# A change to a kernel

A Trainium2 kernel in Tile. Each change is traced through the code before it is run; then its result is given, and at the end why.

## The inputs

From the reference program:

~~~python
D_MODEL = 1024
BATCH = 1
SEQ = 512
DEPTH = 1
N_META = 16
D_FF = 2816
RET_HEADS = 4
RET_DK = 256
RET_DV = 512
RET_CHUNK = 128
ATT_HEADS = 8
ATT_DH = 128
IDX_HEADS = 8
IDX_DH = 64
TOPK_MAX = 256
DSA_QBLOCK = 32
ROPE_THETA = 10000.0
EPS = 1e-6
RET_QK = RET_HEADS * RET_DK
RET_V = RET_HEADS * RET_DV
ATT_W = ATT_HEADS * ATT_DH
IDX_Q = IDX_HEADS * IDX_DH
IN_SPLITS = (RET_QK, RET_QK, RET_V, RET_V, ATT_W, ATT_W, ATT_W, IDX_Q, IDX_DH, IDX_HEADS, D_MODEL, D_MODEL)
D_IN = sum(IN_SPLITS)
kernel_name = 'hybrid_retention_dsa_macaron'
_drawn_inputs = setup_inputs
def setup_inputs(seed: int = 0) -> dict:
    key = jax.random.key(seed)
    ks = jax.random.split(key, 16)
    f32 = jnp.float32
    def dense(k, fan_in, fan_out):
        return jax.random.normal(k, (DEPTH, fan_in, fan_out), f32) * fan_in ** -0.5
    def gain(k, shape):
        return 1.0 + 0.02 * jax.random.normal(k, shape, f32)
    return {
        'x': jax.random.normal(ks[0], (BATCH, SEQ, D_MODEL), f32),
        'meta_tokens': jax.random.normal(ks[1], (N_META, D_MODEL), f32),
        'ffn1_norm': gain(ks[2], (DEPTH, D_MODEL)),
        'ffn1_w_gate': dense(ks[3], D_MODEL, D_FF),
        'ffn1_w_up': dense(ks[4], D_MODEL, D_FF),
        'ffn1_w_down': dense(ks[5], D_FF, D_MODEL),
        'mix_norm': gain(ks[6], (DEPTH, D_MODEL)),
        'w_in': dense(ks[7], D_MODEL, D_IN),
        'w_ret_out': dense(ks[8], RET_V, D_MODEL),
        'w_att_out': dense(ks[9], ATT_W, D_MODEL),
        'w_mix_out': dense(ks[10], D_MODEL, D_MODEL),
        'ffn2_norm': gain(ks[11], (DEPTH, D_MODEL)),
        'ffn2_w_gate': dense(ks[12], D_MODEL, D_FF),
        'ffn2_w_up': dense(ks[13], D_MODEL, D_FF),
        'ffn2_w_down': dense(ks[14], D_FF, D_MODEL),
        'final_norm': gain(ks[15], (D_MODEL,)),
    }
def setup_inputs(seed=0):
    import zlib
    import numpy as np
    out = dict(_drawn_inputs(seed))
    spreads = {}
    factors = {'ffn1_norm': 5.001, 'mix_norm': 3.563, 'ffn2_norm': 7.467, 'final_norm': 2.86}
    for name, (base, spread) in spreads.items():
        noise = np.random.default_rng([zlib.crc32(name.encode()), seed]).standard_normal(out[name].shape)
        drawn = base * np.exp(spread * noise) if base else spread * noise
        out[name] = __import__('jax').numpy.asarray(drawn.astype(out[name].dtype))
    for name, factor in factors.items():
        out[name] = (out[name] * factor).astype(out[name].dtype)
    return out
~~~

## The kernel

This version passes the check below. Parts that the changes do not touch are left out, as marked.

~~~python
import math
from contextlib import ExitStack
import numpy as np
import concourse.bass as bass
import concourse.tile as tile
from concourse import mybir
from concourse.masks import make_identity
from concourse._compat import with_exitstack
F32 = mybir.dt.float32
F32R = mybir.dt.float32r
AF = mybir.ActivationFunctionType
ALU = mybir.AluOpType
PSUM = bass.MemoryType.PSUM
DRAM = bass.MemoryType.DRAM
P = 128
D = 1024
KD = D // P
S = 512
NM = 16
# ... lines 20 to 37 left out
OFF_RQ, OFF_RK, OFF_RV, OFF_RG = 0, 1024, 2048, 4096
OFF_AQ, OFF_AK, OFF_AV = 6144, 7168, 8192
OFF_IQ, OFF_IK, OFF_GR, OFF_GA = 9216, 9728, 9800, 10824
KQ = [0, 112, 240, 256, 496]
UB = 240
# ... lines 43 to 68 left out
def kernel_body(ctx: ExitStack, tc: tile.TileContext, x, meta, g1, wg1, wu1, wd1, gm,
# ... lines 70 to 77 left out
    def pool(name, bufs=1, space=None, side=None):
# ... lines 79 to 104 left out
        raw = wpool.tile([P, 2048], F32, tag="raw", name="raw", bufs=2)
# ... lines 106 to 143 left out
    def new_x(k, at=0):
# ... lines 145 to 169 left out
    def sum_columns(f, col, n=S):
        ends = [min(b * P, n - P) for b in range(-(-n // P))]
# ... lines 172 to 234 left out
    UNITS = ((0, 2), (2, 4), (6, 4), (10, 4), (14, 4), (18, 4))
# ... lines 236 to 269 left out
    def transfers(rate):
        share["due"] += rate
        while share["due"] >= 1:
            share["due"] -= 1
            do = next(sums_left, None)
# ... lines 275 to 277 left out
            tc.add_manual_dep(do().ins, last.name, mybir.DependencyInfo(mybir.DependencyClass.Sync, mybir.DependencyReason.DATA), reason="pace")
# ... lines 279 to 290 left out
    def steps_through(steps, lead=lambda i: 2, rate=lambda i: 0.0):
        ws, at = {}, {"upper": 2, "lower": 2}
# ... lines 293 to 326 left out
    class Sevens:
# ... lines 328 to 331 left out
        def wsum(self):
            return self.sums.tile([P, 4 * self.n], F32, tag="wsum", name="wsum", bufs=2)
# ... lines 334 to 337 left out
        def bank(self, name):
            return self.banks.tile([P, S], F32, tag="bank", name=name)
# ... lines 340 to 344 left out
        def hidden(self, f, src, which=(0, 1)):
            hid = self.hid
            if f not in hid:
                h, l = (self.hidp.tile([P, 2, self.width], F32R, tag=f"h{c}{f // 2 % 3}", name=f"h{c}")[:, :, : self.n]
                        for c in "hl")
                for i in range(2):
                    hid[f + i] = (h[:, i, :], l[:, i, :])
                hid[f, 2] = (h, l)
            return in_two(src, *(hid[f, 2] if len(which) == 2 else hid[f + which[0]]))
# ... lines 354 to 390 left out
        def seven(self, src_w, f, take, soon=False):
# ... lines 392 to 484 left out
    if True:
# ... lines 486 to 489 left out
        banks = sts.enter_context(pool("stps", 4, PSUM))
# ... lines 491 to 495 left out
        def bank(name):
            return banks.tile([P, S], F32, tag="bank", name=name)
# ... lines 498 to 512 left out
        half = (slice(0, D // 2), slice(D // 2, D))
# ... lines 514 to 524 left out
        first_raw = [wpool.tile([P, 2048], F32, tag="raw", name="raw", bufs=2)[:, : KD * P]
                     .rearrange("p (k c) -> p k c", k=KD) for _ in range(2)]
# ... lines 527 to 575 left out
        tp.update(pool=st_pool, bufs=3)
        new_ident2(fp)
        gap(fp, GAP1 - P // 2 - 16)
        sums = fp.tile([P, 5], F32, tag="sums", name="sums")
# ... lines 580 to 679 left out
        tp.update(pool=nrms.enter_context(pool("nrm", 1, side="right")), bufs=3)
# ... lines 681 to 754 left out
        steps = down(0, 4, keep_sums)
# ... lines 756 to 884 left out
        def rope_ops(at, cols):
# ... lines 886 to 889 left out
            return [lambda: tt(t1, a, cs, ALU.mult), lambda: tt(t2, b, sn, ALU.mult),
                    lambda: tt(t1, t1, t2, ALU.subtract), lambda: tt(t2, a, sn, ALU.mult),
                    lambda: split(t1, *at[0]), lambda: tt(t1, b, cs, ALU.mult),
                    lambda: tt(t2, t2, t1, ALU.add), lambda: split(t2, *at[1])]
        def rope_beside(at, cols):
            ops = []
            def do(i, j):
                if i == 0:
                    ops.extend(rope_ops(at, cols))
                for op in ops[i:j]:
                    op()
            return {2: lambda: do(0, 2), 8: lambda: do(2, 4), 10: lambda: do(4, 5), 12: lambda: do(5, 7), 13: lambda: do(7, 8)}
# ... lines 902 to 905 left out
        class Values:
            PRODUCTS = [("11", "B11", "X"), ("12", "B21", "Z"), ("s2", "T2", "X"), ("s1", "T1", "Y"),
                        ("21", "T3", "X"), ("12", "B22", "Y"), ("22", "T4", "X")]
# ... lines 909 to 916 left out
            def sums(self, n, j):
                q = self.q
                if n == 1 and j == 0:
                    q["s1"], q["s2"] = place("s1"), place("s2")
                a11, a12, a21, a22, s1_, s2_ = (q[i][:, j : j + 2] for i in ("11", "12", "21", "22", "s1", "s2"))
                if n == 1:
                    nc.vector.tensor_tensor(s1_, a21, a22, ALU.add)
                    nc.vector.tensor_tensor(s2_, s1_, a11, ALU.subtract)
                elif n == 3:
                    nc.vector.tensor_tensor(a21, a11, a21, ALU.subtract)
                else:
                    nc.vector.tensor_tensor(a12, a12, s2_, ALU.subtract)
# ... lines 929 to 933 left out
            def leave(self, i, half, r):
                nc.gpsimd.dma_start(vst[2 * self.u + i, :, :, 2 * half : 2 * half + 2, :].rearrange("p c b d -> p c (b d)"),
# ... lines 936 to 953 left out
            def take(self, bank_, r):
                v = self.by_columns(r)
                nc.vector.tensor_tensor(v, self.by_tokens(self.d[bank_ + "w"]), v, ALU.add)
            def steps(self, nxt, beside):
# ... lines 958 to 960 left out
                def step(i):
                    n, name, bank_ = self.PRODUCTS[i // 2]
                    j, onto = i % 2 * 2, i // 2 in (2, 4, 5, 6)
                    def pre():
                        if i in early_sums:
                            self.sums(*early_sums[i])
                    def run(w, lower):
# ... lines 968 to 991 left out
                        if i == 9:
                            self.take("X", d[7])
                            self.leave(1, 1, d[7])
                        if i == 11:
                            self.take("Y", d[5])
# ... lines 997 to 1003 left out
                        if nxt and i in after:
                            nxt.load(after[i])
# ... lines 1006 to 1019 left out
        units = [Values(0, OFF_RV), Values(1, OFF_RV + 2 * S), Values(2, OFF_AV)]
        steps += [early_step(i) for i in range(len(early))]
        steps += units[0].steps(units[1], meanwhile) + [gate_step(OFF_GR, 0)]
        steps += units[1].steps(units[2], rope_beside(ret_k, slice(0, T))) + [gate_step(OFF_GR + P, 1)]
        steps += units[2].steps(None, rope_beside(ret_q, REAL))
# ... lines 1025 to 1034 left out
        with tc.manual_schedule(engines=BUSY):
            pr = s1.spare("l", "pr")
            nc.vector.tensor_tensor(pr[:, 0, :], halves(psus[0])[1], st[0], ALU.mult)
            lower = s1.hidden(2, pr[:, 0, :], (0,))
# ... lines 1039 to 1043 left out
            lower = s1.hidden(2, pr[:, 1, :], (1,))
# ... lines 1045 to 1048 left out
            s1.banks = bankst.enter_context(pool("f1banks", 8, PSUM))
# ... lines 1050 to 1079 left out
    def rope_swap(ps, cos, sin, half, n, eng=nc.gpsimd):
        a, b = tmp(), tmp()
        av, bv = a[:, :n], b[:, :n]
        for r in range(0, P, 2 * half):
            lo, hi = slice(r, r + half), slice(r + half, r + 2 * half)
# ... lines 1085 to 1090 left out
    def index_steps():
# ... lines 1092 to 1097 left out
        for j in (3, 2, 1):
            n = P * (j + 1)
            m = S // n
            for h0 in range(0, IH, 2 * m):
                qs = slice((j - 1) * P, j * P)
                banks = [sm_tile("pssc") for _ in range(2)]
                for g in range(m):
                    for r, ps in enumerate(banks):
# ... lines 1106 to 1108 left out
                rels = [tmp() for _ in banks]
                for rel, ps in zip(rels, banks):
# ... lines 1111 to 1133 left out
    def tails(p, n):
        tp.update(v=stacked(p, "vtail", S), p=stacked(p, "ptail", n))
    def split_values(raw, parts, apart=False):
        src, (hi, lo) = raw[:, 2:4], (p[:, 2:4, :] for p in parts)
        split(raw[:, :2], *(p[:, :2, :] for p in parts))
        nc.scalar.activation(hi, src, AF.Copy)
        late = lambda: nc.vector.tensor_tensor(lo, src, hi.bitcast(F32), ALU.subtract)
        if apart:
            return late, split_values_of(parts)
        late()
        return split_values_of(parts)
    def split_values_of(parts):
        return [(parts[0][:, c, :], parts[1][:, c, :], tp["v"][:TR, c * P : (c + 1) * P]) for c in range(4)]
# ... lines 1147 to 1150 left out
    def split_rows(src, t, order):
        nc.scalar.activation(t[:NM], src, AF.Copy)
        at = [32 * i for i in range(1, 3) if order[i] == "h"][0]
        nc.scalar.activation(t[at : at + NM], src, AF.Copy)
        at = 32 * order.index("l")
        nc.vector.tensor_tensor(t[at : at + NM], src, t[:NM].bitcast(F32), ALU.subtract)
# ... lines 1157 to 1173 left out
    if True:
        TT = nc.vector.tensor_tensor
        heads = [dict(t=[], sg=[], o=[]) for _ in range(RH)]
# ... lines 1177 to 1185 left out
            heads[0]["raw"] = [rt.tile([P, S], F32, tag="to", name="vraw", bufs=4) for _ in range(4)]
# ... lines 1187 to 1197 left out
        def index_queries(i):
            late = slice(P, S)
            a, b = ia[:, :, :NL], ib[:, :, :NL]
            if i < 2:
                t, tb = ((a, cosi), (b, sini))[i]
                TT(t, t, tb[:, late].unsqueeze(1).to_broadcast([P, 4, NL]), ALU.mult)
            elif i == 2:
                TT(a, a, b, ALU.add)
                for r, own, far in sides_of:
                    nc.scalar.activation(iqx[own, r::2, :], a[own], AF.Copy)
            else:
                for r, own, far in sides_of:
                    TT(iqx[far, r::2, :], a[own], iqx[own, r::2, :].bitcast(F32), ALU.subtract)
        def index_keys(i):
            a, b = ka[:64, :S], kb_[:64, :S]
            if i == 0:
                TT(a, a, cosi[:64], ALU.mult)
                TT(b, b, sini[:64], ALU.mult)
            elif i == 1:
                TT(a, a, b, ALU.add)
                for r in (0, 64):
                    nc.scalar.activation(ikh[r : r + 64], a, AF.Copy)
            else:
                for r in (0, 64):
                    TT(ikl[r : r + 64], a, ikh[r : r + 64].bitcast(F32), ALU.subtract)
# ... lines 1223 to 1225 left out
        def values_in(h):
            if not vr.get("parts"):
                vr["parts"] = [rt.tile([P, 4, S], F32R, tag=f"vo{i}", name="vo") for i in range(2)]
            parts, raw = vr["parts"], heads[h]["raw"]
            if h == 0:
                lows = [in_two(raw[c], *(p[:, c, :] for p in parts)) for c in range(4)]
            else:
                lows = [in_two(raw[:, c : c + 2], *(p[:, c : c + 2, :] for p in parts)) for c in (0, 2)]
            heads[h]["vs"] = [(parts[0][:, c, :], parts[1][:, c, :], tp["v"][:TR, c * P : (c + 1) * P]) for c in range(4)]
            for low in lows:
                low()
        def rope_pieces(pa, pb, cs, sn, n, at):
            def new(a, b):
                t = tmp()[:, :n]
                TT(t, a, b, ALU.mult)
# ... lines 1241 to 1245 left out
            TT(a, a, b, ALU.subtract)
            low = in_two(a, *at[0])
# ... lines 1248 to 1252 left out
            low()
            TT(a, a, b, ALU.add)
            low = in_two(a, *at[1])
            yield
            low()
# ... lines 1258 to 1261 left out
        def decayed(h):
            rq, rk, u = ret_q, ret_k, heads[h]["u"]
            prob, low = [], lambda: None
            pss = []
            for kb in range(5):
# ... lines 1267 to 1275 left out
                u0 = UB + NM + KQ[kb] - kb * P
                TT(t[:kn, :n], ps[:kn, :n], u[:kn, u0 : u0 + n], ALU.mult)
                low()
                if kb < 4:
                    ph = rt.tile([P, wide(n)], F32R, tag=f"ph{kb}", name="ph")[:, :n]
                    pl = rt.tile([P, wide(n)], F32R, tag=f"pl{kb}", name="pl")[:, :n]
                    low = in_two(t[:, :n], ph, pl)
# ... lines 1283 to 1293 left out
        def weigh(h, c):
# ... lines 1295 to 1300 left out
            TT(t, ps, d["sg"][c], ALU.mult)
# ... lines 1302 to 1333 left out
        def normed_parts(h, c):
            d = heads[h]
            TT(d["t"][c], d["t"][c], d["rn"], ALU.mult)
            o = tuple(p[:, c, :] for p in vr["parts"])
            d["o"].append(o)
            return in_two(d["t"][c], *o)
        def two_normed_parts(h, c):
            lows = [normed_parts(h, c + i) for i in range(2)]
            for low in lows:
                low()
        raws = {}
        def tiles(key, src, c0, n, nk=KD, width=P):
# ... lines 1346 to 1358 left out
        def proj(name, sl, between, behind):
            def run(w, lower):
                if sl is None:
# ... lines 1362 to 1369 left out
        def steps_of(tiles_, runs):
            return [(*t, r, 0) for t, r in zip(tiles_, runs)]
        THREE = ((2, pair), (4, pair), (7, pair))
        def gates_of(h):
# ... lines 1374 to 1388 left out
            def behind_2(ps):
# ... lines 1390 to 1393 left out
                elif h == 1:
# ... lines 1395 to 1397 left out
            def behind_3(ps):
# ... lines 1399 to 1403 left out
                    picks["steps"] = select_steps()
                elif h == 1:
# ... lines 1406 to 1412 left out
            sums, spread = (6, lambda: norm_sums(p)), (4, lambda: norm_all(p))
            inside = [()] * 4
            if h == 1:
                inside = [((2, pair), (4, pair), sums), ((1, pair), spread, (6, pair)), ((4, pair), (7, pair)),
                          ((4, pair),)]
            elif h:
                inside = [(sums,), ((4, lambda: pick(1)), (7, lambda: norm_all(p))), ((2, lambda: two_normed_parts(p, 2)),), ()]
            runs = [proj("psrg", REAL, i, b) for i, b in zip(inside, (behind_0, behind_1, behind_2, behind_3))]
# ... lines 1421 to 1472 left out
        def outputs(h, beside):
            def step(i):
                def run(w, lower):
                    if h == 0 and i == 0:
                        ixs.close()
                        ap = mx["acc"] = accs.enter_context(pool("acc", 1, side="right"))
                        acc_r.extend(ap.tile([P, S], F32, tag=f"accr{c}", name=f"accr{c}") for c in range(KD))
# ... lines 1480 to 1490 left out
                    for j in range(2):
# ... lines 1492 to 1500 left out
                        else:
                            TT(a, ps, a, ALU.add)
# ... lines 1503 to 1569 left out
        tp.update(pool=rt, bufs=4)
# ... lines 1571 to 1578 left out
        assert next(sums_left, None) is None
        raw = vr["raw"]
# ... lines 1581 to 1598 left out
    with pool("ao") as ao:
        vo = [ao.tile([P, AH, S], F32R, tag=f"vo{i}", name="vo") for i in range(2)]
        ao_parts = [(vo[0][:, c, :], vo[1][:, c, :]) for c in range(AH)]
        with pool("at") as at:
            tp.update(pool=at, bufs=4)
# ... lines 1604 to 1630 left out
            def proj_k():
                w = ck.next()
                parts, ps = halves(mm_tile("psak"))
                mm3(parts, w, xs, KD)
# ... lines 1635 to 1682 left out
            def turned_parts():
                parts = []
                for kb, q0 in enumerate(Q0):
                    ph, pl = part_tiles(kb, S - q0)
                    split(land[kb], ph, pl)
                    parts.append((ph, pl))
                split_rows(land[4], tp["p"][:, :NM], "hlh")
                return parts
            def weigh_turned(h, parts, v):
                ps = mm_tile("psao")[:, :S]
                for kb, q0 in enumerate(Q0):
                    vh, vl = (part[:, kb * P : (kb + 1) * P] for part in v[:2])
                    ph, pl = (part.rearrange("p (a c) -> p a c", a=4) for part in parts[kb])
                    o = ps.rearrange("p (a c) -> p a c", a=4)[:, :, q0 // 4 :]
                    if q0 == 0:
                        (ph, pl), o = parts[kb], ps
# ... lines 1699 to 1701 left out
                split(*(t.rearrange(f"p ({o}) -> p a j c", a=4, j=4) for o, t in zip(("a j c", "j a c", "j a c"), (ps, *ao_parts[h]))))
            def transpose_p():
                parts = []
                for kb in range(4):
# ... lines 1706 to 1715 left out
                    parts.append((ph, pl))
                return parts
            def weigh_v(h, parts, v):
                ps = mm_tile("psao")[:, :S]
                weighted(ps, v, parts)
                split(ps, *ao_parts[h])
            def wide_gate(tile=None):
                if gr.at < gr.n:
                    gate_acc(KD - gr.n + gr.at, gate(gr, at, wide=tile is None))
# ... lines 1725 to 1744 left out
            for h in range(AH):
# ... lines 1746 to 1752 left out
                elif h:
# ... lines 1754 to 1759 left out
                if pend is not None:
# ... lines 1761 to 1791 left out
        steps = []
# ... lines 1793 to 1796 left out
        with pool("ou") as ou:
            tp.update(pool=ou, bufs=3)
# ... lines 1799 to 1828 left out
    TT, STT = nc.vector.tensor_tensor, nc.vector.scalar_tensor_tensor
    xn = [hidp.tile([P, 4, S], F32, tag=f"h{c}", name="xn") for c in "hl"]
    one, two = slice(0, S // 2), slice(S // 2, S)
    late, f2, fin = [], {}, {}
    def catch_up():
        now, late[:] = late[:], []
        for do in now:
            do()
    def to_tokens(c, hc):
        half, j = divmod(c, 4)
        for g in range(2):
            t = hTok[2 * half + g]
            nc.vector.transpose(t.rearrange("p (b j i) -> p b j i", j=4, i=32)[:, :, j, :],
                                hc[:, g * 2 * P : (g + 1) * 2 * P].rearrange("p (b i) -> p b i", i=32))
            if j == 3:
                for a in range(4):
                    nc.gpsimd.dma_start(hx[g * 2 * P : (g + 1) * 2 * P, half, a].rearrange("(b q) e -> q b e", q=32),
# ... lines 1846 to 1852 left out
    ring, waiting = {}, []
    def new_place(name):
        return places.tile([P, 4, S], F32, tag="w", name=name, bufs=4)
    def next_place():
        if waiting:
            u, n = waiting.pop(0)
            u.load(n)
    class Rows:
        ORDER = [("11", "B11", "X"), ("12", "B21", "Z"), ("b", "T2", "X"), ("a", "T1", "Y"),
                 ("c", "T3", "X"), ("d", "B22", "Y"), ("22", "T4", "X")]
        SETS = {"B11": ("m", 0), "B21": ("m", 1), "T1": ("m", 2), "T2": ("m", 3), "B22": ("e", 0), "T3": ("e", 1), "T4": ("m", 0)}
# ... lines 1864 to 1866 left out
        def early_places(self):
            q = self.q
            q["11"], q["a"], q["21"], q["12"] = (new_place(f"w{n}") for n in ("11", "a", "21", "12"))
            q["22"] = places.tile([P, 4, S], F32, tag="e", name="w22")
            q["b"], q["c"], q["d"] = q["11"], q["21"], q["12"]
        def load(self, n):
            t = self.q[n] if self.early else self.q.setdefault(n, new_place(f"w{n}"))
# ... lines 1874 to 1880 left out
        def wsum(self, n, j):
            o, a, b = {"a": ("a", "21", "22"), "b": ("b", "a", "11"), "c": ("c", "11", "21"), "d": ("d", "12", "b")}[n]
            TT(*(self.q[t][:, j : j + 2] for t in (o, a, b)), ALU.add)
        def tokens(self, name, k, t):
# ... lines 1885 to 1887 left out
            return [p[:, (name == "B22") * 2 * P :][:, ts] for p in xs(k + 4 * (name[1] == "2"))]
# ... lines 1889 to 1897 left out
        def add(self, c, bank):
            TT(self.room[c], self.d[bank], self.room[c], ALU.add)
        def silu(self, c, half):
            t = self.room[c]
            for i in range(2):
                nc.scalar.activation(t[:, i], t[:, i], AF.Silu, scale=rcol[:, 2 * half + i : 2 * half + i + 1])
        def gated(self, c, up, gate, half):
            for i in range(2):
                STT(self.room[c][:, i], up[:, i], nrcol[:, 2 * half + i : 2 * half + i + 1], gate[:, i], ALU.mult, ALU.mult)
        def turn(self, c, to, half):
            src = self.room[c]
            cross = f2["rooms"].tile([P, 1024], F32, tag=f"r{to}", name="cross")[:, : 2 * self.n].rearrange("p (b c t) -> p b c t", t=2, c=32)
# ... lines 1910 to 1917 stand in the diff
            t = f2["rooms"].tile([P, 1024], F32, tag=f"r{land}", name="land")[:, : 2 * self.n].rearrange("p (k e) -> p k e", k=self.nf)
            self.d["land", half] = t
            nc.sync.dma_start(t, d.rearrange("(k p) a e -> p k (a e)", p=P))
        def new_hidden(self, make):
            self.hid = [make(c) for c in "hl"]
        def hidden(self, half):
            sl = slice(half * 2 * P, (half + 1) * 2 * P)
            views = [t.rearrange(o, t=2) for t, o in zip((self.d.pop(("land", half)), *(h[:, : self.nf, sl] for h in self.hid)),
                                                         ("p k (q t) -> p k t q", "p k (t q) -> p k t q", "p k (t q) -> p k t q"))]
            return in_two(*views)
        def stationary(self, k, b):
            return [h[:, k, b * P : (b + 1) * P] for h in self.hid]
        def turned_sums(self):
            lands = [self.d.pop(("land", half)) for half in range(2)]
            (b11, b21), (b12, b22) = ((t[:, :2], t[:, 2:]) for t in lands)
            m = [hidp.tile([P, 4, S], F32R, tag=f"h{c}", name=f"h{c}") for c in "hl"]
            e = places.tile([P, 4, S], F32R, tag="e", name="he")
            self.sets = {"m": m, "e": (e[:, :2], e[:, 2:])}
            t3 = f2["rooms"].tile([P, 1024], F32, tag="rB", name="t3")[:, :S].rearrange("p (k e) -> p k e", k=2)
            def parts(src, name, n=1):
                where, at = self.SETS[name]
# ... lines 1939 to 1957 stand in the diff
            return [p[:, at, c : c + P] for p in self.sets[where]]
        def down_load(self, t, n):
            if n in "abcd":
                src = dnsum[self.i, n]
            else:
                r0, c0 = (self.f0 + (int(n[1]) - 1) * 2) * P, (int(n[0]) - 1) * S
                src = wd2[r0 : r0 + 2 * P, c0 : c0 + S]
            nc.sync.dma_start(t, src.rearrange("(k p) c -> p k c", p=P))
# ... lines 1966 to 1978 stand in the diff
                            o = home[2 * half + t, c]
                            STT(o, d[bank_][:, t], by, o, ALU.mult, ALU.add)
                def run(w, lower):
                    if not onto:
                        d[bank_] = f2["ps"].tile([P, 1024], F32, tag=("d1", "d0")[bank_ == "X"], name="psd").rearrange("p (t c) -> p t c", t=2)
                    ps = d[bank_]
                    for t in range(2):
                        for k in range(2):
                            h, l = self.of_set(name, k, t)
                            for m, (a, b) in enumerate(((h, w[0]), (h, w[1]), (l, w[0]))):
                                nc.tensor.matmul(ps[:, t], a, b[:, k, :], start=not onto and k + m == 0,
                                                 stop=k == 1 and m == 2, skip_group_check=onto)
                        if t == 0:
                            lower()
                            catch_up()
                    late.append(take)
                    for do in posts.get(i, ()):
                        do()
                return (pre, lambda: d[i], run, 0)
            return [step(i) for i in range(7)]
        def steps(self, posts):
            def step(i):
                n, name, bank_ = self.ORDER[i // 2]
                j, onto = i % 2 * 2, bank_ in [p[2] for p in self.ORDER[: i // 2]]
                def run(w, lower):
# ... lines 2004 to 2015 left out
                    for do in posts.get(i, ()):
                        do()
                return (lambda: None, lambda: self.q[n][:, j : j + 2], run, 0)
            return [step(i) for i in range(14)]
    class Plain(Rows):
        def steps(self, posts):
            d = {}
            def step(i):
                def pre():
                    if i % 2 == 0:
                        t = d[i] = wpool.tile([P, 2048], F32, tag="raw", name="raw", bufs=2).rearrange("p (k c) -> p k c", k=4)
# ... lines 2027 to 2029 left out
                def run(w, lower):
                    if i == 0:
                        enter()
                        self.banks = new_down(("d0", "d1"))
                    for b in range(4):
                        for k in range(2):
                            xh, xl = xs(2 * i + k)
                            for m, (a, v) in enumerate(((xh, w[0]), (xl, w[0]), (xh, w[1]))):
                                nc.tensor.matmul(self.banks[b], a[:, b * P : (b + 1) * P], v[:, k, :],
# ... lines 2039 to 2042 left out
                    for do in posts.get(i, ()):
                        do()
                return (pre, lambda: d[i // 2 * 2][:, i % 2 * 2 : i % 2 * 2 + 2], run, 0)
            return [step(i) for i in range(4)]
        def gates(self):
            t = f2["rooms"].tile([P, 1024], F32, tag="rA", name="st").rearrange("p (t c) -> p t c", t=4)
            self.room["A"] = t
            for b in range(4):
                nc.scalar.activation(t[:, b], self.banks[b][:, : self.n], AF.Silu, scale=rcol[:, b : b + 1])
        def turned(self):
# ... lines 2053 to 2055 left out
            for half in range(2):
                for i in range(2):
                    b = 2 * half + i
                    STT(t[:, b], self.banks[b][:, self.n :], rcol[:, b : b + 1], t[:, b], ALU.mult, ALU.mult)
                    nc.vector.transpose(cross[:, half, :, :, i], t[:, b].rearrange("p (b k) -> p b k", k=32))
                d = hts[0, half, : self.n]
                for a in range(4):
                    nc.gpsimd.dma_start(d.rearrange("(b i) a e -> a i b e", i=32)[a],
                                        cross[32 * a : 32 * a + 32, half].rearrange("p b c t -> p b (c t)"))
                self.d["land", half] = land[:, half]
                nc.sync.dma_start(land[:, half], d.rearrange("(k p) a e -> p k (a e)", p=P))
    units = [(Plain, Rows)[i > 0](i, f0, nf) for i, (f0, nf) in enumerate(UNITS)]
    u0, u1 = units[:2]
    u1.early_places()
    waiting += [(u, n) for u in units[2:] for n in ("11", "12", "b", "a", "c", "d", "22")]
# ... lines 2071 to 2083 left out
    def new_t(n):
        if n == 1:
            tsum[1] = ts1
            TT(ts1, xn[0][:, :, one], xn[0][:, :, two], ALU.subtract)
        elif n == 4:
            tsum[4] = tsum[2]
            STT(tsum[4], tsum[2], -1.0, xn[1][:, :, one], ALU.mult, ALU.subtract)
        else:
            t = tsum[n] = f2["rooms"].tile([P, 1024], F32, tag=("rC", "rB")[n - 2], name=f"ts{n}").rearrange("p (k t) -> p k t", k=4)
            if n == 2:
                STT(t, ts1, -1.0, xn[1][:, :, two], ALU.mult, ALU.subtract)
            else:
                TT(t, xn[1][:, :, two], xn[0][:, :, two], ALU.subtract)
    def split_t(n):
        late.append(in_two(tsum[n], *(t[:, n - 1] for t in f2["tt"])))
# ... lines 2099 to 2115 left out
    def mo_tile(c, w, lower):
# ... lines 2117 to 2120 left out
        hc, xc = hcs.pop(c), xn[c // 4][:, c % 4, :]
        TT(hc, ps, hc, ALU.add)
        nc.scalar.activation(xc, hc, AF.Identity, scale=gains[:, 2, c : c + 1])
        low = in_two(xc, *(t[:, :S] for t in new_x(c)))
        to_tokens(c, hc)
        low()
        if c + 4 < KD:
            residual(c + 4)
        for do in beside_mo[c]:
            do()
# ... lines 2131 to 2134 left out
    def in_order(b, c, ps):
        t = hTok[b][:, c * S : (c + 1) * S]
        o = home[b, c] = free.pop()
        for a in range(4):
            view = [x.rearrange("p (j a i) -> p a j i", a=4, i=32)[:, a] for x in (o, ps)]
            STT(view[0], view[1], 0.5, t[:, a * P : (a + 1) * P].rearrange("p (j i) -> p j i", i=32), ALU.mult, ALU.add)
        free.append(t)
    def add_sums(b, c, ps, q=slice(0, S)):
        if (b, c) not in home:
            return in_order(b, c, ps)
        t = home[b, c][:, q]
        STT(t, ps, 0.5, t, ALU.mult, ALU.add)
    def products(parts, u, b, k, w, j, first, last):
        h, l = u.stationary(k, b)
        for i, (a, m) in enumerate(((h, w[0]), (h, w[1]), (l, w[0]))):
            for ps, cs in parts:
# ... lines 2151 to 2153 left out
    def new_down(names):
        banks = []
        for t in names:
            t = f2["ps"].tile([P, 1024], F32, tag=t, name="psd")
            banks += [t[:, :S], t[:, S:]]
        return banks
# ... lines 2160 to 2162 left out
    def down(u, c, k0, banks, first=True, last=True, posts=(), taken_by=None, where=("d0", "d1"), held_last=False, put_off=late, rows=range(4)):
        d = {}
        def pre():
            held = last_raw if held_last else down_raw
            if not held:
                t = wpool.tile([P, 2048], F32, tag="raw", name="raw", bufs=2).rearrange("p (h k c) -> p h k c", h=2, k=2)
                held.extend(t[:, i] for i in range(2))
            held.append(held.pop(0))
# ... lines 2171 to 2173 left out
        def run(w, lower):
            if k0 == 0 and first:
                banks.extend(new_down(where))
            for i, b in enumerate(rows):
                for k in range(2):
                    products([(banks[b], wide)], u, b, k0 + k, w, k, first and k0 + k == 0, last and k0 + k == u.nf - 1)
                if i == 1:
                    lower()
                    catch_up()
            for do in posts:
                do()
            if last and k0 == u.nf - 2:
                def take():
                    for b in range(4):
                        add_sums(b, c, banks[b])
                        if taken_by:
# ... lines 2190 to 2197 stand in the diff
        nc.scalar.activation(junk[:, : t.shape[-1]], t, AF.Square, scale=1.0 / 32, accum_out=dst)
    def finish(b, c):
        sums, cs = fin["sums"], slice(c * 512, (c + 1) * 512)
        square_sum(home[b, c], sums[:, b, c : c + 1])
        TT(fin["hg"][b][:, cs], home[b, c], fin["gfb"][:, cs], ALU.mult)
        if c == 0:
            nc.vector.tensor_scalar(sums[:, b, 0:1], sums[:, b, 0:1], EPS, None, ALU.add)
            return None
        return root(b, sums[:, b, 1:2])
    def root(b, last):
        r = fin["p"].tile([P, 2], F32, tag="fr", name="fr", bufs=4)
        nc.vector.tensor_tensor(r[:, 0:1], last, fin["sums"][:, b, 0:1], ALU.add)
        nc.gpsimd.tensor_tensor(r[:, 1:2], r[:, 0:1], mhalf[:, 0:1], ALU.pow)
        return r[:, 1:2]
    def scaled_by(b, r, cs, on_act, by):
# ... lines 2213 to 2217 left out
        by.dma_start(out[b * P : (b + 1) * P, cs], t)
    def hid_tile(c):
        return hidp.tile([P, 4, S], F32R, tag=f"h{c}", name=f"h{c}")
    def last_tile(c):
        return places.tile([P, 4, S], F32R, tag="w", name=f"h{c}", bufs=4)
    def posts_of(u):
        i = u.i
        nxt = units[i + 1] if i + 1 < len(units) else None
        prev = units[i - 1] if i else None
        at = {j: [] for j in range(14)}
        def put(j, *do):
            at[j] += do
        gate_of = lambda c, half: lambda: u.silu(c, half)
        if u is u0:
            put(0, lambda: split_t(1), lambda: new_t(2))
            put(1, lambda: split_t(2), lambda: new_t(3), lambda: squares(0))
            put(2, lambda: split_t(3), lambda: new_t(4), lambda: squares(1), lambda: squares(2), lambda: squares(3), token_norm)
# ... lines 2235 to 2241 stand in the diff
            put(6, lambda: late.append(prev.hidden(1)))
            put(1, lambda: u.wsum("b", 2))
# ... lines 2244 to 2266 stand in the diff
        return at
    wo = [u.steps(posts_of(u)) for u in units]
    steps += wo[0]
# ... lines 2270 to 2284 stand in the diff
            down_raw.extend(t[:, j] for j in range(2))
# ... lines 2286 to 2317 stand in the diff
    for k0 in (0, 2):
        _, _, run, at_ = down(u5, 0, k0, c0, where=("x", "z"), **({"taken_by": finish} if k0 else {"posts": (tail_weights,), "rows": (2, 3, 0, 1)}))
        steps.append((lambda: None, lambda k0=k0: last_raws[0][:, k0 : k0 + 2], run, at_))
    pair = []
    def other_parts(n, c):
        if not pair:
            t = wpool.tile([P, 2048], F32R, tag="raw", name="wpair", bufs=2)
            pair.extend((t[:, :1024], t[:, 1024:]))
        return [t[:, : n * c].rearrange("p (k c) -> p k c", k=n) for t in pair]
    for i in range(lead_from + 3, n_units - 2, 4):
        steps[i] = (*steps[i], other_parts)
# ... lines 2329 to 2334 left out
    fin["sums"] = fp.tile([P, 4, 16], F32, tag="sums", name="sums")
# ... lines 2336 to 2340 left out
    with tc.manual_schedule(engines=BUSY | {mybir.EngineType.SP}):
        c1 += [new_bank(t) for t in LAST]
        ends = [(c1[b], wide) for b in range(3)] + [(c1[3][:, one], one)]
        for b, end in enumerate(ends):
            for k in range(4):
                products([end], u5, b, k, ws[k // 2], k % 2, k == 0, k == 3)
        left, right = slice(0, 512), slice(512, D)
        sp = nc.sync
        add_sums(0, 1, c1[0])
        r0 = finish(0, 1)
        add_sums(1, 1, c1[1])
# ... lines 2352 to 2354 left out
        ends.append((new_bank(LAST[0])[:, : S // 2], two))
        for k in range(4):
            products(ends[4:], u5, 3, k, ws[k // 2], k % 2, k == 0, k == 3)
        add_sums(2, 1, c1[2])
# ... lines 2359 to 2361 left out
        sums, hg = fin["sums"], fin["hg"]
        for i, (ps, q) in enumerate(ends[3:]):
            cs = slice(S + q.start, S + q.stop)
            add_sums(3, 1, ps, q)
            square_sum(home[3, 1][:, q], sums[:, 3, 1 + i : 2 + i])
            TT(hg[3][:, cs], home[3, 1][:, q], fin["gfb"][:, cs], ALU.mult)
            if i == 0:
                nc.vector.tensor_tensor(sums[:, 3, 0:1], sums[:, 3, 1:2], sums[:, 3, 0:1], ALU.add)
                scaled_by(2, r2, left, False, sp)
                scaled_by(2, r2, right, True, sp)
        r3 = root(3, sums[:, 3, 2:3])
# ... lines 2373 to 2378 left out
def kernel(**inputs):
# ... lines 2380 to 2384 left out
    given.update(_constants())
# ... lines 2386 to 2395 left out
~~~

## The check

Each version is built for the chip and then run in the instruction-level simulator with its race detector on. The run must end, and the outputs must be finite and agree with the reference within bounds. A version can fail by a data race, a semaphore race, a deadlock, NaN or inf, wrong values, a read of memory that it has not written, or a refusal by the build. The simulator fills memory that was never written with NaN and refuses most reads of bytes that still belong to an earlier tile. Tile gives a tile its slot at its first write; tiles of one tag take their slots in the order in which the code first writes them, while other ready work may be reordered; a deadlock over slots is found when the kernel is built.

## Change 1, to the kernel above

~~~diff
--- before.py
+++ after.py
@@ -1910,8 +1910,9 @@
             for t in range(2):
                 nc.vector.transpose(cross[:, :, :, t], src[:, t].rearrange("p (b k) -> p b k", k=32))
             d = hts[self.i % 2, half, : self.n]
+            by = nc.sync if self.i == len(UNITS) - 1 else nc.gpsimd
             for a in range(4):
-                nc.gpsimd.dma_start(d.rearrange("(b i) a e -> a i b e", i=32)[a],
+                by.dma_start(d.rearrange("(b i) a e -> a i b e", i=32)[a],
                                     cross[32 * a : 32 * a + 32].rearrange("p b c t -> p b (c t)"))
         def fetch(self, land, half):
             d = hts[self.i % 2, half, : self.n]
@@ -1939,19 +1940,12 @@
                 views = [src.rearrange("p k (q t) -> p k t q", t=2)]
                 views += [t[:, at : at + n].rearrange("p s (k t q) -> p (s k) t q", k=2, t=2) for t in self.sets[where]]
                 late.append(in_two(*views))
-            def late_half():
-                TT(t3, b22, b12, ALU.subtract)
-                parts(b22, "B22")
-                parts(t3, "T3")
-            def early_half():
-                parts(lands[0], "B11", 2)
-                TT(b12, b11, b12, ALU.subtract)
-            def sums():
-                STT(b22, b12, -1.0, b22, ALU.mult, ALU.subtract)
-                parts(lands[1], "T1", 2)
-            def last_sum():
-                STT(b21, b22, -1.0, b21, ALU.mult, ALU.subtract)
-            return late_half, early_half, sums, last_sum, lambda: parts(b21, "T4")
+            return {2: (lambda: TT(t3, b22, b12, ALU.subtract),),
+                    3: (lambda: parts(b22, "B22"),),
+                    4: (lambda: parts(lands[0], "B11", 2), lambda: TT(b12, b11, b12, ALU.subtract)),
+                    5: (lambda: parts(t3, "T3"), lambda: STT(b22, b12, -1.0, b22, ALU.mult, ALU.subtract)),
+                    6: (lambda: parts(lands[1], "T1", 2), lambda: STT(b21, b22, -1.0, b21, ALU.mult, ALU.subtract)),
+                    8: (lambda: parts(b21, "T4"),)}
         def of_set(self, name, k, t):
             where, at = self.SETS[name]
             c = k * 2 * P + t * P
@@ -1966,13 +1960,14 @@
         TAKES = {0: ((0, 0, 0.5),), 1: ((0, 0, 0.5),), 2: ((0, 1, 0.5),), 3: ((1, 1, -0.5),),
                  4: ((1, 1, -0.5),), 5: ((0, 1, 0.5),), 6: ((1, 0, -0.5),)}
         def sums_down(self, slots, posts):
-            d = {}
+            d = self.blocks = {}
             def step(i):
                 n, name, bank_ = self.ORDER[i]
                 onto = bank_ in [p[2] for p in self.ORDER[:i]]
                 def pre():
-                    d[i] = slots(i)
-                    self.down_load(d[i], n)
+                    if i not in d:
+                        d[i] = slots(i)
+                        self.down_load(d[i], n)
                 def take():
                     for c, half, by in self.TAKES[i]:
                         for t in range(2):
@@ -2190,8 +2185,10 @@
                             taken_by(b, c)
                 if taken_by:
                     take()
+                elif put_off is late:
+                    late.append(take)
                 else:
-                    put_off.append(take)
+                    put_off.extend(lambda b=b: add_sums(b, c, banks[b]) for b in range(4))
         return (pre, lambda: d["raw"], run, 0)
     def square_sum(t, dst):
         junk = fin["p"].tile([P, 512], F32, tag="junk", name="junk", bufs=2)
@@ -2235,7 +2232,8 @@
             put(3, load_gf, lambda: split_t(4), u.gates, lambda: u1.wsum("b", 0), lambda: late.append(u.turned))
             return at
         put(1, lambda: u.copy("A", "p1", "X"))
-        put(2, lambda: put_off and put_off.pop()())
+        for j in (0, 1, 2, 6):
+            put(j, lambda: put_off and put_off.pop(0)())
         put(3, lambda: u.add("A", "Z"), lambda: late.append(gate_of("A", 0)))
         if u.early:
             put(4, lambda: prev.new_hidden(hid_tile), lambda: late.append(prev.hidden(0)))
@@ -2244,23 +2242,26 @@
             put(6, lambda: u.wsum("d", 0))
             put(7, lambda: u.wsum("d", 2))
         else:
-            sums = []
-            put(2, lambda: sums.extend(prev.turned_sums()), lambda: sums[0]())
-            put(4, lambda: sums[1]())
-            put(5, lambda: sums[2]())
-            put(6, lambda: sums[3]())
-            put(8, lambda: sums[4]())
+            sums = {}
+            def sum_step(j):
+                if j == 2:
+                    sums.update(prev.turned_sums())
+                for do in sums[j]:
+                    do()
+            for j in (2, 3, 4, 5, 6, 8):
+                put(j, lambda j=j: sum_step(j))
         put(5, lambda: u.copy("B", "u2", "X"))
         put(7, lambda: u.copy("C", "p5", "Y"))
         put(9, lambda: u.add("C", "X"))
         put(11, lambda: u.add("B", "Y"), lambda: late.append(gate_of("B", 1)))
+        if nxt is None:
+            put(9, lambda: load_ends(0))
+            put(11, lambda: load_ends(1))
+            put(12, lambda: load_last(0), lambda: load_last(1))
         put(12, lambda: u.gated("C", u.room["C"], u.room["B"], 1), lambda: u.turn("C", "D", 1), lambda: u.fetch("C", 1))
         put(13, lambda: u.gated("A", u.d["X"], u.room["A"], 0), lambda: late.append(turn_rest))
         for j in range(5 if u.early else 1, 12 if u.early else 14, 2):
             put(j, next_place)
-        if nxt is None:
-            put(11, lambda: load_last(0))
-            put(13, lambda: load_last(1))
         def turn_rest():
             u.turn("A", "B", 0)
             u.fetch("D", 0)
@@ -2270,15 +2271,14 @@
     def woven(i, places_):
         for j, s in enumerate(wo[i]):
             steps.append(s)
-            if j in places_:
-                steps.append(places_[j])
+            steps.extend(places_.get(j, ()))
     put_off = []
     def downs(u, posts, **kw):
         banks = ([], [])
         kw = kw or {"put_off": put_off}
         return [down(u, c, k0, banks[c], posts=p, held_last=bool("where" in kw and c and k0), **(kw if c else {}))
                 for (c, k0), p in zip([(c, k0) for c in range(2) for k0 in range(0, u.nf, 2)], posts)]
-    woven(1, dict(zip((9, 13), downs(u0, ((), ())))))
+    woven(1, {j: [d] for j, d in zip((9, 13), downs(u0, ((), ())))})
     def halves_of_raw(i):
         if not down_raw:
             t = wpool.tile([P, 2048], F32, tag="raw", name="raw", bufs=2).rearrange("p (h k c) -> p h k c", h=2, k=2)
@@ -2286,32 +2286,27 @@
         down_raw.append(down_raw.pop(0))
         return down_raw[-1]
     for i in (2, 3, 4):
-        woven(i, dict(zip(range(7, 14), units[i - 1].sums_down(halves_of_raw, {}))))
+        d = units[i - 1].sums_down(halves_of_raw, {})
+        woven(i, {**{j: [d[j - 7]] for j in range(7, 12)}, 13: d[5:]})
     u4, u5 = units[4:]
     tail_w = []
-    def last_halves():
-        u5.new_hidden(last_tile)
-        lows = [u5.hidden(half) for half in (1, 0)]
-        for low in lows:
-            low()
+    def last_half(half):
+        if half:
+            u5.new_hidden(last_tile)
+        u5.hidden(half)()
     last_raws = {}
     def load_last(c):
         t = last_raws[c] = new_place("raw")
         nc.sync.dma_start(t, wd2[u5.f0 * P : (u5.f0 + 4) * P, c * S : (c + 1) * S].rearrange("(k p) c -> p k c", p=P))
     def tail_weights():
         tail_w.extend(split_w(last_raws[1][:, i : i + 2, :]) for i in (0, 2))
-    ends = {}
-    def halves_of_place(i):
-        if i < 2:
-            return halves_of_raw(i)
-        if i == 6:
-            return halves_of_raw(i)
-        j = (i - 2) // 2
-        if j not in ends:
-            ends[j] = new_place("raw")
-        return ends[j][:, i % 2 * 2 :][:, :2]
-    d = u4.sums_down(halves_of_place, {6: (last_halves,)})
-    woven(5, {7: d[0], 10: d[1]})
+    def load_ends(j):
+        t = new_place("raw")
+        for i in (0, 1):
+            d = u4.blocks[2 + 2 * j + i] = t[:, 2 * i : 2 * i + 2]
+            u4.down_load(d, Rows.ORDER[2 + 2 * j + i][0])
+    d = u4.sums_down(halves_of_raw, {4: (lambda: last_half(1),), 6: (lambda: last_half(0),)})
+    woven(5, {7: d[:1], 10: d[1:2]})
     n_units = len(steps)
     c0, c1 = [], []
     steps += d[2:]
~~~

### Trace

1. The hunks, in order.
- `turn`: for `self.i == 5` the four writes of `cross` to `hts` move from `nc.gpsimd` to `nc.sync`.
- `turned_sums`: returns a dict for steps 2, 3, 4, 5, 6, 8; touches `lands`, `t3` (tag `rB`), `m` (tags `hh`, `hl`), `e`.
- `sums_down`: `d` is also `self.blocks`; `pre` skips a filled entry.
- `down`: a put-off take becomes four lambdas.
- `posts_of`: pops at steps 0, 1, 2, 6; `sum_step`; `load_ends` at 9 and 11; both `load_last` at 12.
- `woven`: a list per place; `d[5:]` follows step 13 in units 2 to 4.
- Tail: `last_half(1)` after `d[4]`, `last_half(0)` after `d[6]`; `load_ends` fills blocks 2 to 5 from tag `w` (4 slots).

2. The `turn` write. Is a plain copy legal on `nc.sync`? Source and destination are fp32 in SBUF and DRAM, with no cast, accumulate or transpose flag; the Trainium skill's DMA page ties casts and accumulates to GpSimd, not a plain copy. Partitions come from dim 0, `32*a : 32*a+32`. `fetch` then reads the bytes just written on the same queue. The skill says two DMAs on one engine are not ordered without a completion wait, but the overlap on `hts[1, half]` is a tracked dependency, so Tile adds that wait. Closed.

3. Values of `turned_sums`. Is any operand overwritten before its split? With b11, b21 in `lands[0]` and b12, b22 in `lands[1]`:
- step 2: t3 = b22 - b12.
- step 3: `parts(b22, "B22")`, low part in the next `catch_up`.
- step 4: B11 and B21 split, then b12 = b11 - b12. t3 already has the old b12.
- step 5: T3 split, then b22 = -b12 - b22. The low part of B22 was appended at step 3.
- step 6: T1 and T2 split, then b21 = -b22 - b21. The low parts of B11 and B21 were appended at step 4.
- step 8: T4 from b21.
These are the former equations in the former sequence. A later-traced overwrite gets a WAR wait. The body between lines 2004 and 2015, which should hold the `catch_up`, is left out; sums_down's printed `run` calls it at `t == 0`, before its posts. Values close.

4. When are the sets read? d[0] (B11, m0) is traced after step 7, and T4 overwrites m0 at step 8 or later. d[2] (T2, m3) comes after step 9 at the earliest, with T2 split at 6. d[4] (T3, e1) follows its split at 5. d[6] follows T4. The next unit first writes `e` at its step 3, and d[5] and d[6] are traced after step 13 of the current one. Closed.

5. The room `rB`. t3 is now read by its high split at step 5 and by its low subtraction at the next `catch_up`. In the same post list comes `put(5, lambda: u.copy("B", "u2", "X"))`, after `sum_step(5)`. The body of `copy` is left out; by `room["A"]` with tag `rA` it probably opens a new `rB` tile, and the number of slots is left out too. With one slot, the copy's write needs t3 released, and t3's release needs a subtraction traced after the copy. Is that a cycle?

6. The subtraction needs t3 (step 2), the high part (step 5) and its place in `e` (owned since step 3). None of these needs the copy. A scheduler that takes ready work issues it and the slot frees; the copy is merely later. Products accumulating onto X at step 8 wait for the copy, and nothing in step 6's subtraction waits for step 8. A cycle arises only if the engines keep program order: the copy would hold its engine, and a weight split behind it could hold the vector queue ahead of the subtraction. The printed `manual_schedule` here opens after the steps list, for the c1 ends; whether lines 2329 to 2334 wrap the steps in another is left out. No deadlock follows from the printed lines, but this is the thinnest place.

7. The other rooms. `lands[1]` is `rC` (half 1 fetched to "C"). Its low split is appended at step 6 and runs in the next `catch_up`; `copy("C")` comes at 7 in the posts. `lands[0]` is `rD`, with its last split of b21 from step 8; `turn("C","D",1)` comes at 12. Both reads are traced before the reuse.

8. Put-off adds. u0's second `down` runs after step 13 of u1 and extends `put_off` by four; u2's steps 0, 1, 2, 6 pop b = 0, 1, 2, 3. Do the banks `d0`, `d1` stay held past a new owner? The next `psd` tiles come with units[1]'s d[0], traced after u2's step 7. The last pop is at 6, so all four readers precede it. `home[b, 1]` is made by `in_order` before d[0]'s take, which is later still. `b=b` binds; `put_off is late` is true for the default, since `late[:] = []` keeps the same list. Later units find the list empty. Closed.

9. Tag `w` at u5. `waiting` has 28 entries. u1 pops four (5, 7, 9, 11), u2 to u4 seven each, so 25; u5 pops c at 1, d at 3, "22" at 5. Slots held after step 5: a, c, d, 22. `load_ends(0)` at 9 takes a's (weights of steps 6, 7). `load_ends(1)` at 11 takes c's (8, 9). `load_last(0)` at 12 takes d's (10, 11). `load_last(1)` takes that of "22", whose last half serves step 13. Is that half's split still to come? In the printed `run`, matmuls use `w[1]` before `lower()` is called, so `lower` serves a later step; step 13's low split is traced by step 12's run, before the post. Nothing in that split waits for a later sync DMA. Closed.

10. `last_half(1)` after d[4] writes two new `w` tiles while L0 and L1 stay live, so it needs E0 (blocks 2, 3) and E1 (blocks 4, 5). By the same reading, d[5]'s low split is traced by d[4]'s run. d[6] uses `halves_of_raw`, not a place. Land 1 comes from step 12; land 0 from `turn_rest`, called in a `catch_up` after step 13; `hidden(0)` comes after d[6]. Both keys exist.

11. Blocks. `load_ends(j)` fills indices 2+2j and 3+2j with `ORDER` names b, a, then c, d. From step 9 to d[2] there are six steps, from 11 to d[4] five, so `pre` likely finds them filled. How far ahead of its step `pre` is called is left out. `u4`, `load_last` and `last_half` are bound before the posts run. The count of steps stays equal: 14 + 7 per middle unit, 14 + 2 in u5, so `n_units` is unchanged.

12. Weighing. Values, DRAM order, PSUM ownership and places close. The riskiest new access is T3's low subtraction after the step-5 copy into `rB`; it closes on its operands, t3 and a place in `e`, none of which waits for the copy, provided that the steps are not held in program order. The forecast is a pass, with a slot deadlock as the main alternative.

Verdict before the run: it passes the check (chance of passing: 66 in 100).

### Result

The version deadlocked.

~~~text
DeadlockException: Deadlock detected!
Tile u2_12657 (needed by I-12658, InstActivation from kernel.py::1897) is waiting for a slot of tag 'rB' of pool 'rooms2' (bufs=1); all of that tag's slots are held by t3_12595.
If the tiles on a line above must be live at the same time, raise bufs= for their tag or give some of them another tag.
  line 2387, in kernel: with tile.TileContext(nc) as tc:
~~~

## Trying a fix

Step 5 of the trace named this wait: `u2` needs the single `rB` slot that `t3` holds, while the low subtraction comes in the next `catch_up`. Step 6 wrongly relied on reordering. Splitting T3 at step 3 restores the reader before the copy.

~~~diff
--- before.py
+++ after.py
@@ -1942,7 +1942,7 @@
                 late.append(in_two(*views))
             return {2: (lambda: TT(t3, b22, b12, ALU.subtract),),
-                    3: (lambda: parts(b22, "B22"),),
+                    3: (lambda: parts(b22, "B22"), lambda: parts(t3, "T3")),
                     4: (lambda: parts(lands[0], "B11", 2), lambda: TT(b12, b11, b12, ALU.subtract)),
-                    5: (lambda: parts(t3, "T3"), lambda: STT(b22, b12, -1.0, b22, ALU.mult, ALU.subtract)),
+                    5: (lambda: STT(b22, b12, -1.0, b22, ALU.mult, ALU.subtract),),
                     6: (lambda: parts(lands[1], "T1", 2), lambda: STT(b21, b22, -1.0, b21, ALU.mult, ALU.subtract)),
                     8: (lambda: parts(b21, "T4"),)}
~~~

T3's high part is now traced at step 3 and its low part likely at step 4's `catch_up`, so `rB` has no later reader when step 5 opens `u2`. T3 uses the half of `e` beside B22, and its value is fixed at step 2. The same order for `lands[1]` and the copy at step 7 rests on `catch_up` preceding the posts. The `w` places of the last unit could still hide a second deadlock. Chance of passing: 68 in 100.

The patched version passed the check.

The run confirms that splitting T3 at step 3 frees the slot in time; it was not run on a chip. The patch cures the fault for the check and does not quiet it. It gives up only part of the spreading: B22 and T3 are again split in one step, as in `late_half`. Splitting T3 at step 4 might serve as well, if `catch_up` precedes the posts at step 5. That step 4's `catch_up` takes T3's low part was a guess at left-out lines, as was the order of `catch_up` and posts at step 7; the pass agrees with both but isolates neither.

## Why change 1 failed

With one slot, an order that does not lean on reordering has the last read of the tile that holds it traced before the first write of the next tile of its tag. Tile gives a slot at the first write, and ready work may be reordered, but where the engines keep program order nothing promises that a later-traced read overtakes a write that waits for its slot. What held the subtraction back is not named; likely it was the order kept on the engines. Before the change `late_half` split T3 at step 2, well ahead of `u.copy("B", "u2", "X")`, and that protected these lines.

On a chip. The build stops while the instructions are being ordered, so no program exists and nothing reaches a chip.

The trace in hindsight. Step 6 went wrong. Step 5 had the exact conflict and asked whether it was a cycle. Step 6 closed it with "A scheduler that takes ready work issues it and the slot frees", although reordering of other ready work is permitted, not promised. It named the program-order case itself and then set it aside.

The printed code gave the warning: the passing kernel split T3 three steps before the copy, and `late.append` defers the last read past the post list that requests the slot. Step 7 applied the right test to the other rooms, that reads be traced before the reuse; by that test `rB` failed. The patched version meets it, if step 4's `catch_up` runs where it was guessed to.

Step 4's "d[4] (T3, e1) follows its split at 5" fits the high part; the low part comes at the next `catch_up`, still before d[4].

To carry over. When a change moves a split whose low half goes on a deferred list, check that the list is emptied before the code first writes the next tile of the source's tag; with one slot, a last read traced after that write can deadlock the build.
